# A change to a kernel

A Trainium2 kernel in raw Bass. Each change is traced through the code before it is run; then its result is given, and at the end why.

## The inputs

From the reference program:

~~~python
D_MODEL = 1024
BATCH = 1
SEQ = 1024
DEPTH = 1
DEC_BATCH = 8
DEC_SEQ = 4
PAST_LEN = 256
PAGE_SIZE = 128
H_M = 4
DH_M = 128
W_M = H_M * DH_M
CHUNK = 64
F_BIAS_LO = 3.0
F_BIAS_HI = 6.0
H_D = 4
DQK_D = 64
DV_D = 2 * DQK_D
W_D = H_D * DV_D
Q_BLOCK = 128
D_FF = 2816
CONV_W = 3
EPS = 1e-6
IN_SIZES = (W_M, W_M, W_M, W_M, 2 * H_M, H_D * 2 * DQK_D, H_D * 2 * DQK_D, W_D, D_MODEL, D_MODEL)
D_IN = 4 * W_M + 2 * H_M + 2 * H_D * 2 * DQK_D + W_D + 2 * D_MODEL
kernel_name = 'hybrid_mlstm_diffattn_convffn_step'
~~~

The reference program's inputs, by name, type and shape:

~~~text
x_prompt: float32 [1, 1024, 1024]
x_sample: float32 [8, 4, 1024]
c_prompt: float32 [1, 1024]
c_sample: float32 [8, 1024]
cache_k: float32 [1, 20, 128, 4, 128]
cache_v: float32 [1, 20, 128, 4, 128]
page_table: int32 [8, 2]
state_C: float32 [1, 8, 4, 128, 128]
state_n: float32 [1, 8, 4, 128]
state_m: float32 [1, 8, 4]
state_conv: float32 [1, 8, 2, 2816]
w_ada: float32 [1, 1024, 6144]
b_ada: float32 [1, 6144]
g_pre_mix: float32 [1, 1024]
g_post_mix: float32 [1, 1024]
w_in: float32 [1, 1024, 5640]
b_if: float32 [1, 8]
g_mlstm: float32 [1, 512]
lambda_q1: float32 [1, 64]
lambda_k1: float32 [1, 64]
lambda_q2: float32 [1, 64]
lambda_k2: float32 [1, 64]
g_diff: float32 [1, 512]
w_proj_m: float32 [1, 512, 1024]
w_proj_d: float32 [1, 512, 1024]
w_out: float32 [1, 1024, 1024]
g_pre_ffn: float32 [1, 1024]
g_post_ffn: float32 [1, 1024]
w_up: float32 [1, 1024, 5632]
conv_w: float32 [1, 3, 2816]
conv_b: float32 [1, 2816]
w_down: float32 [1, 2816, 1024]
~~~

## The kernel

This version passes the check below. Parts that the changes do not touch are left out, as marked.

~~~python
import math
from contextlib import ExitStack
import concourse.bass as bass
from concourse import mybir
from concourse.alu_op_type import AluOpType as ALU
ACT = mybir.ActivationFunctionType
F32 = mybir.dt.float32
F32R = mybir.dt.float32r
I32 = mybir.dt.int32
AX_X = mybir.AxisListType.X
P = 128
D_MODEL, SEQ, DEC_B, DEC_T, PAST, PAGE = 1024, 1024, 8, 4, 256, 128
H, DH, DQK, D_FF, CONV_W = 4, 128, 64, 2816, 3
W_MIX = H * DH
D_IN = 4 * W_MIX + 2 * H + 3 * W_MIX + 2 * D_MODEL
# ... lines 16 to 18 left out
TS = DEC_B * DEC_T
T = SEQ + TS
NTB, TB = 3, T // 3
KT = D_MODEL // P
NCH = SEQ // P
NTT = NCH + 1
# ... lines 25 to 28 left out
ADA_CHUNKS = 6 * D_MODEL // NC_
TOK_C = TS + 1
# ... lines 31 to 40 left out
def build(nc, ins, outs):
    I, O = ins, outs
# ... lines 43 to 58 left out
    GATES = scratch("gate_scratch", (2, TOK_C, D_MODEL))
# ... lines 60 to 66 left out
    X1 = scratch("x1_scratch", (T, D_MODEL))
# ... lines 68 to 102 left out
        def wait(self, engine, name):
            engine.wait_ge(self.sem, self.at[name])
    def load_chunk(sp, slot, src, kt, split_before=None):
# ... lines 106 to 121 left out
        order = products(kt)
# ... lines 123 to 185 left out
    def of_tokens(which, t):
        A = ada_t[:, which]
        return A[:, :, TS:TS + 1].broadcast_to((P, KT, P)) if t < NCH else A[:, :, 0:TS]
    def transposed_banks(b, r):
        return ps[:, b:b + 2, :].rearrange("p b (k n) -> p b k n", k=4)[:, :, :, 0:r]
    with ExitStack() as scope:
# ... lines 192 to 197 left out
        sb("arena", [P, XS * D_MODEL + D_FF + D_MODEL])
        def at(name, first, shape, dt=F32):
            return nc.alloc_sbuf_tensor_at(name, shape, dt, offset=arena_at + 4 * first)
        x_in = at("x_in", 0, [P, XS, D_MODEL])
        ffrows = at("ff_rows", XS * D_MODEL, [20, D_FF])
        c_rows = at("c_rows", XS * D_MODEL + D_FF, [NCOND, D_MODEL])
# ... lines 204 to 218 left out
        sq = sb("sq", [P, D_MODEL], mybir.dt.bfloat16)
        st = sb("st", [P, NTT, 3])
# ... lines 221 to 240 left out
        order = [(p, q) for q in range(4) for p in (0, 1)]
# ... lines 242 to 249 left out
        def ada_cols(n):
            p, q = order[n]
            return w_cols(I["w_ada"][0], p * D_MODEL + q * NC_)
        def load_ada(eng, n):
            eng.dma_start(w_ada[:, n % WS, :].rearrange("p (k n) -> p k n", k=KT), ada_cols(n)).then_inc(s_wada[n % WS], 16)
        with nc.Block() as block:
            @block.gpsimd
            def _(pool):
# ... lines 258 to 268 left out
                def x_rstd(t):
                    r = tile_rows(t)
                    pool.wait_ge(s_xv, t + 1)
                    pool.tensor_tensor(st[0:r, t, 2:3], st[0:r, t, 1:2], minus_half[0:r, 0:1], ALU.pow).then_inc(s_xr, 1)
# ... lines 273 to 299 left out
                pool.dma_start(b_if[:, 0:1], I["b_if"][0, 0:H].unsqueeze(1).broadcast_to((H, NCH)).unsqueeze(2))\
                    .then_inc(s_rl, 16)
                pool.dma_start(b_if[:, 1:2], I["b_if"][0, H:2 * H].unsqueeze(1).broadcast_to((H, NCH)).unsqueeze(2))\
                    .then_inc(s_rl, 16)
                pool.dma_start(m_in[1][:], I["state_m"][0].rearrange("b h -> h b").unsqueeze(2)).then_inc(s_rl, 16)
# ... lines 305 to 314 left out
                pool.dma_start(ENDS[0].unsqueeze(1), f_sum[0][:, P - 1:P]).then_inc(s_ends, 16)
                pool.dma_start(ENDS[1].unsqueeze(1), a_max[0][:, P - 1:P]).then_inc(s_ends, 16)
# ... lines 317 to 322 left out
                pool.dma_start(m_in[0][:], ENDS[2].unsqueeze(1)).then_inc(s_mrun, 16)
                pool.dma_start(O["m_prompt"][0, 0].unsqueeze(1), m_run[:, NCH:NCH + 1]).then_inc(s_rst, 16)
# ... lines 325 to 327 left out
                pool.dma_start(ENDS[3].unsqueeze(1), rows[0][:, Q_INTER, P - 1:P]).then_inc(s_rst, 16)
                pool.dma_start(DECD[0].unsqueeze(1), rows[1][:, Q_INTER, DEC_T - 1:DEC_T]).then_inc(s_rst, 16)
                pool.dma_start(O["m_sample"][0].rearrange("b h -> h b").unsqueeze(2), m_t[1][:, DEC_T - 1:DEC_T]).then_inc(s_rst, 16)
                pool.wait_ge(s_rst, 96)
            @block.sync
            def _(sp):
# ... lines 334 to 353 left out
                def gate_store(g):
                    sp.wait_ge(s_grow, g + 1)
                    sp.dma_start(GATES[g // 4, :, g % 4 * NC_:(g % 4 + 1) * NC_], gate_row[:, g % 4, :]).then_inc(s_gst[g % 4], 16)
# ... lines 357 to 370 left out
            def _(act):
# ... lines 372 to 383 left out
                def x_square(t):
# ... lines 385 to 388 left out
                    act.activation(sq[0:r, :], x_in[0:r, s, :], ACT.Square, accum_out=st[0:r, t, 0:1]).then_inc(s_xss, 1)
# ... lines 390 to 469 left out
            def _(dve):
                dve.memset(c_t[:], 0.0).then_inc(s_czero, 1)
                dve.memset(ones[:], 1.0).then_inc(s_czero, 1)
                def x_stat(t):
                    r = tile_rows(t)
                    dve.wait_ge(s_xss, t + 1)
                    dve.tensor_scalar(st[0:r, t, 1:2], st[0:r, t, 0:1], 1.0 / D_MODEL, EPS, ALU.mult, ALU.add).then_inc(s_xv, 1)
                def x_scale(t):
                    r, s = tile_rows(t), t % XS
                    dve.wait_ge(s_xr, t + 1)
                    dve.tensor_scalar(x_in[0:r, s, :], x_in[0:r, s, :], st[0:r, t, 2:3], None, ALU.mult).then_inc(s_xs, 1)
# ... lines 481 to 756 left out
    SCALE_M = DH ** -0.5
    PV1 = DH + 1
# ... lines 759 to 761 left out
    with ExitStack() as scope:
# ... lines 763 to 769 left out
        mix = sb("mix", [P, 2, NCH, DH])
# ... lines 771 to 781 left out
        with nc.Block() as block:
            @block.sync
            def _(sp):
# ... lines 785 to 794 left out
                sp.dma_start(decay_p[:], ENDS[3].unsqueeze(0).broadcast_to((P, H * NCH))).then_inc(n_rows, 16)
                load_chunk(sp, 0, w_cols(I["w_in"][0], 2 * NC_), KT, MZ0 + 1)
                for u in range(UNITS):
# ... lines 798 to 801 left out
                    if i == 2:
                        sp.wait_ge(tr_free, fills_before(NCH * h + 1) - 1)
                        for dst, src in ((O["k_prompt"], k_tok), (O["v_prompt"], v_tok)):
# ... lines 805 to 885 left out
            def _(dve):
                def out_rows(u):
                    dve.wait_ge(a_pv, u + 1)
                    dve.tensor_scalar(mix[:, u // NCH % 2, u % NCH, :], ps[:, BO, 0:DH], stat[:, u % 2, 2:3], None, ALU.mult).then_inc(a_out, 1)
                def norm(h):
                    dve.wait_ge(a_sq, NCH * (h + 1))
                    q = ssq[:, h % 2]
                    dve.tensor_scalar(q[:, 0, :], q[:, 0, :], 1.0 / DH, EPS, ALU.mult, ALU.add).then_inc(a_ms, 1)
                    dve.wait_ge(o_rstd, h + 1)
                    dve.tensor_tensor(mix[:, h % 2], mix[:, h % 2], q[:, 1, :].unsqueeze(2).broadcast_to((P, NCH, DH)),
# ... lines 896 to 903 left out
                for u in range(UNITS):
# ... lines 905 to 910 left out
                    dve.tensor_tensor(diag, diag, mask_q[:].unsqueeze(1).broadcast_to((P, 2, P)), ALU.add).then_inc(a_max_, 1)
# ... lines 912 to 938 left out
            def _(pe):
# ... lines 940 to 985 left out
                for u in range(UNITS):
# ... lines 987 to 1008 left out
                    for c in range(i + 1):
                        mm = pe.matmul(ps[:, BO, 0:DH], p_t[:, c, :], v_tok[:, c, :], start=(c == 0), stop=(c == i))
# ... lines 1011 to 1020 left out
    PE_STEPS = (["tok", "s_m", "num1"] + [("kt", 0)] + [x for b in B8[1:] for x in (("sc", b - 1), ("kt", b))] + [("sc", DEC_B - 1)]
                + ["pt", "pv", "o_cols", ("ct", 0)] + [x for b in B8[1:] for x in (("cq", b - 1), ("ct", b))] + [("cq", DEC_B - 1)]
                + ["n_new", ("cu", 0), "h_cols", ("cu", 1)])
# ... lines 1024 to 1068 left out
        order = products(KT)
# ... lines 1070 to 1086 left out
    with ExitStack() as scope:
# ... lines 1088 to 1101 left out
        mv_tok = sb("mv_tok", [P, PV1])
# ... lines 1103 to 1124 left out
        num1 = sb("num1", [P, PV1])
# ... lines 1126 to 1130 left out
        with nc.Block() as block:
            @block.sync
            def _(sp):
# ... lines 1134 to 1137 left out
                sp.dma_start(table[:], I["page_table"].rearrange("b g -> (b g)").unsqueeze(0)).then_inc(d_tables, 16)
# ... lines 1139 to 1157 left out
                for h in range(H):
                    for name, rows in (("k_sample", ks_tok), ("v_sample", vs_tok)):
                        sp.dma_start(O[name][0].rearrange("b t h d -> (b t) h d")[:, h, :], rows[quad(h), :]).then_inc(d_st, 16)
                for n in range(2):
                    until((AT_H, DEC_TILES)[n])
                    for b in (HALF_B * n + 1, HALF_B * n + 3):
                        dvs.wait(sp, ("ca", b, H - 1))
                        sp.dma_start(O["C_sample"][0, b - 1:b + 1].rearrange("b h v d -> v (b h) d"), C[:, b - 1:b + 1, :, :]).then_inc(d_st, 16)
                for h in range(H):
                    sp.dma_start(O["n_sample"][0][:, h, :], n8[TS * h:TS * h + DEC_B, :]).then_inc(d_st, 16)
# ... lines 1168 to 1181 left out
            def _(act):
                act.dma_start(colq[:], ROWD.rearrange("q h t -> (h t) q").unsqueeze(2)).then_inc(d_small, 16)
                for h in range(H):
                    act.dma_start(g_bc[quad(h), :], ROWD[Q_G, h:h + 1, :].broadcast_to((TS, TS))).then_inc(d_small, 16)
                act.dma_start(dec_bc[:], DECD[0].rearrange("(h b) -> h b", h=H).unsqueeze(0).broadcast_to((P, H, DEC_B))).then_inc(d_small, 16)
                for h in range(H):
                    rows = I["state_n"][0][:, h, :]
                    act.dma_start(dec8[TS * h:TS * h + DEC_B, :], DECD[0, DEC_B * h:DEC_B * (h + 1)].unsqueeze(1)).then_inc(d_small, 16)
                    act.dma_start(n_tok[quad(h), :], rows.unsqueeze(1).broadcast_to((DEC_B, DEC_T, P))).then_inc(d_small, 16)
# ... lines 1191 to 1206 left out
                for n, (dst, nm, scale) in enumerate(((ks_tok[:], "tok_k", 1.0), (vs_tok[:], "tok_v", 1.0), (mk_tok[:], "tok_mk", SCALE_M),
                                                      (mv_tok[:, 0:DH], "tok_mv", 1.0))):
# ... lines 1209 to 1241 left out
                acs.done(act.activation(junk[:], num1[:, 0:DH], ACT.Square, accum_out=nq[:, 1:2]), "sq_h")
                until(DEC_TILES + 1)
            @block.vector
            def _(dve):
# ... lines 1246 to 1249 left out
                dvs.done(dve.memset(mv_tok[:, DH:PV1], 1.0), "one")
# ... lines 1251 to 1264 left out
                dvs.done(dve.tensor_copy(num1[:], ps[:, 5, 0:PV1]), "num1")
# ... lines 1266 to 1293 left out
                dvs.done(dve.tensor_scalar(o_s[:, 1:2], o_s[:, 0:1], 1.0 / DH, EPS, ALU.mult, ALU.add), "o_ms")
# ... lines 1295 to 1299 left out
                dvs.done(dve.tensor_tensor(kw, mk_tok[:].unsqueeze(1).broadcast_to((P, DEC_B, P)), wm[:].unsqueeze(2).broadcast_to((P, DEC_B, P)),
# ... lines 1301 to 1306 left out
                dvs.done(dve.scalar_tensor_tensor(out=num1[:, 0:DH], in0=ps[:, 2, 0:P], scalar=colq[:, Q_INTER:Q_INTER + 1], in1=num1[:, 0:DH],
                                                  op0=ALU.mult, op1=ALU.add), "num")
                dvs.wait(dve, "nqi")
                dvs.done(dve.tensor_tensor(nq[:, 0:1], nq[:, 0:1], num1[:, DH:PV1], ALU.add), "den")
# ... lines 1311 to 1317 left out
                dvs.done(dve.tensor_scalar(num1[:, 0:DH], num1[:, 0:DH], nq[:, 2:3], None, ALU.mult), "h")
# ... lines 1319 to 1327 left out
                dvs.done(dve.tensor_scalar(nq[:, 2:3], nq[:, 1:2], 1.0 / DH, EPS, ALU.mult, ALU.add), "ms")
                pos.wait(dve, "pow_h")
                dvs.done(dve.tensor_scalar(num1[:, 0:DH], num1[:, 0:DH], nq[:, 3:4], None, ALU.mult), "hn")
# ... lines 1331 to 1336 left out
                pes.wait(dve, "h_cols")
# ... lines 1338 to 1344 left out
            def _(pe):
# ... lines 1346 to 1371 left out
                for h in range(H):
                    mm = pe.matmul(ps[quad(h), 5, 0:PV1], w_s[quad(h), :], mv_tok[quad(h), :], start=True, stop=True, skip_group_check=True)
# ... lines 1374 to 1448 left out
                def state_updates(n):
                    for h in range(H):
                        mm = pe.matmul(ps[:, h, :], mv_tok[quad(h), 0:DH], kw[quad(h), HALF_B * n:HALF_B * (n + 1), :], start=True, stop=True)
# ... lines 1452 to 1457 left out
                pes.done(pe.transpose(ps[:, 4, 0:P], num1[:, 0:DH], ident[:]), "h_cols")
# ... lines 1459 to 1464 left out
    NPE_STEPS = ([("kT", 0), ("vT", 0), ("s", 0)]
# ... lines 1466 to 1468 left out
    NACT_STEPS = ([("v", 0), ("d", 0), ("v", 1), ("d", 1)]
                  + [x for c in CH for x in (([("v", c + 1), ("d", c + 1)] if 1 <= c < NCH - 1 else [])
                                             + (OPEN[0:4] if c == 0 else []) + [("sq", c)] + (OPEN[4:8] if c == 0 else []))]
                  + ["c_out"])
    NDVE_STEPS = (["ones", ("kw", 0), ("w", 0)]
                  + [x for c in CH for x in (([("kw", c + 1)] if c + 1 < NCH else [])
                                             + [("st", c), ("neg", c), ("abs", c), ("floor", c), ("rec", c), ("h", c)]
# ... lines 1476 to 1481 left out
    npe, nac, ndv, npo = (Steps("n_pe", NPE_STEPS), Steps("n_act", NACT_STEPS), Steps("n_dve", NDVE_STEPS),
# ... lines 1483 to 1494 left out
    n_st = sem("n_st")
    with ExitStack() as scope:
        cur[0] = scope
        LS = 3
        mq, mk, mv = (sb(f"z_m{x}", [P, LS, H, P]) for x in "qkv")
        g_bc = sb("g_chunk", [P, LS, H, P])
        i_bc = sb("i_chunk", [P, LS, H, P])
        gate_out_t = sb("gate_out_t", [P, 2, TB])
        sb("unused", [P, (BRANCH_AT - nc.sbuf_base) // 4])
        assert nc.sbuf_base == BRANCH_AT
        sb("branch_home", [P, H + 2, SEQ])
        mo_g, br_d = branch[:, 0:H], branch[:, H:H + 2]
        k_w = sb("k_w", [P, 2, H, P])
        v_1 = sb("v_1", [P, 2, H, PV1])
        w_t = sb("w_t", [P, 2, H, P])
        den = sb("den", [P, 2, 4, H])
        mix = sb("mix_m", [P, 2, H, DH])
        c_dec = sb("c_dec", [P, H, PV1])
        sqj = sb("sq_m", [P, H, DH])
        c_st = sb("c_st", [P, 2, H, PV1])
        c_out = sqj
        BK, BV, BS, BN, BC, BO, BG = 0, 1, 2, 3, 5, 1, 7
        def col(q, c):
            return rows_t[:, q, :].rearrange("p (h c) -> p h c", h=H)[:, :, c]
        def over(ap, n):
            return ap.unsqueeze(2).broadcast_to((P, H, n))
        def flat(ap):
            return ap.rearrange("p h k -> p (h k)")
        def bank4(b):
            return ps[:, b, :].rearrange("p (h k) -> p h k", h=H)
        def pair_banks(b, n):
            return ps[:, b:b + 2, 0:2 * PV1].rearrange("p g (h v) -> p g h v", h=2)[:, :, :, 0:n]
        def by_pair(ap):
            return ap.rearrange("p (g h) v -> p g h v", g=2)
        with nc.Block() as block:
            @block.sync
            def _(sp):
                def load(c):
                    s = c % LS
                    for dst, z in ((mk, Z_MK), (mv, Z_MV), (mq, Z_MQ)):
                        sp.dma_start(dst[:, s], ZT[z:z + H, :, c * P:(c + 1) * P].rearrange("h p t -> p h t")).then_inc(n_l[s], 16)
                    for dst, q in ((g_bc, Q_G), (i_bc, Q_INTER)):
                        sp.dma_start(dst[:, s], ROWS[q, :, c * P:(c + 1) * P].unsqueeze(0).broadcast_to((P, H, P))).then_inc(n_l[s], 16)
                def gates(t):
                    gate_out(sp, t - 1, gate_out_t[:, (t - 1) % 2, :])
                    gate_weights(sp, t)
                until = counted(gates, DEC_TILES + 1)
                load(0)
                load(1)
                for h in range(H):
                    sp.dma_start(mo_g[:, h], ZT[Z_MO + h, :, 0:SEQ]).then_inc(n_mo, 16)
                load(2)
                until(M_TILE0 + 1)
                for h in range(2):
                    sp.dma_start(br_d[:, h], BRANCH[h]).then_inc(n_br[h], 16)
                for c in CH:
                    until(AT_NUM[c])
                    if c + LS < NCH:
# ... lines 1553 to 1562 stand in the diff
                    sp.wait_ge(n_br[i], 16)
            @block.gpsimd
            def _(pool):
                def exponents(c):
                    s = c % LS
                    pool.wait_ge(n_l[s], 80 * (c // LS + 1))
                    npo.done(pool.tensor_tensor(g_bc[:, s], mask_s[:].unsqueeze(1).broadcast_to((P, H, P)), g_bc[:, s], ALU.subtract), ("neg", c))
                    npo.wait(pool, ("neg", c))
                    npo.done(pool.tensor_tensor(g_bc[:, s], g_bc[:, s], over(col(Q_A, c), P), ALU.add), ("nega", c))
                def state_query(c):
                    npo.done(pool.tensor_tensor(i_bc[:, c % LS], i_bc[:, c % LS], mq[:, c % LS], ALU.mult), ("qi", c))
                exponents(0)
                exponents(1)
                state_query(1)
                for c in CH:
                    if c + 1 < NCH:
                        ndv.wait(pool, ("st", c))
                        npo.done(pool.tensor_tensor(c_dec[:], c_st[:, 1 - c % 2], decay_p[:].rearrange("p (h c) -> p h c", h=H)[:, :, c + 1]
                                                    .unsqueeze(2).broadcast_to((P, H, PV1)), ALU.mult), ("cd", c + 1))
                    ndv.wait(pool, ("ms", c))
                    npo.done(pool.tensor_tensor(den[:, c % 2, 3, :], den[:, c % 2, 2, :], minus_half[:, 0:H], ALU.pow), ("pow", c))
                    if c + 2 < NCH:
                        exponents(c + 2)
                        state_query(c + 2)
            @block.scalar
            def _(act):
                def gates(t):
                    act.wait_ge(tile_done, TILEG + t)
                    act.wait_ge(gate_stored[(t - 1) % 2], 16 * ((t - 1) // 2))
                    act.activation(gate_out_t[:, (t - 1) % 2, :], ps[:, BG, 0:TB], ACT.Sigmoid).then_inc(gate_evac, 1)
                    n = behind(t)
                    if n is not None:
                        split_hi(act, n % 2, loads_of(n), TILEG + t - 1)
                until = counted(gates, DEC_TILES + 1)
                def out_gates(h):
                    act.wait_ge(n_mo, 16 * H)
                    nac.done(act.activation(mo_g[:, h], mo_g[:, h], ACT.Sigmoid), ("mo", h))
                    nac.wait(act, ("mo", h))
                    nac.done(act.activation(mo_g[:, h], mo_g[:, h], ACT.Copy, scale=gain_t[:, h:h + 1]), ("mog", h))
                def prepare(c):
                    s = c % 2
                    npe.wait(act, ("vT", c))
                    ndv.wait(act, "ones")
                    if c >= 2:
                        npe.wait(act, ("cu", c - 2))
                    nac.done(act.activation(v_1[:, s, :, 0:DH], bank4(BV), ACT.Copy), ("v", c))
                    npo.wait(act, ("nega", c))
                    nac.done(act.activation(flat(g_bc[:, c % LS]), flat(g_bc[:, c % LS]), ACT.Exp), ("d", c))
                until(M_TILE0 + 1)
                prepare(0)
                prepare(1)
                for c in CH:
                    s = c % 2
                    if 1 <= c < NCH - 1:
                        prepare(c + 1)
                    until(AT_NUM[c] + 1)
                    if c == 0:
                        out_gates(0)
                        out_gates(1)
                    ndv.wait(act, ("h", c))
                    if c:
                        ndv.wait(act, ("ssum", c - 1))
                    nac.done(act.activation(flat(sqj[:]), flat(mix[:, s]), ACT.Square), ("sq", c))
                    until(AT_TR[c] + 1)
                    if c == 0:
                        out_gates(2)
                        out_gates(3)
                    until(AT_NEXT[c] + 1)
# ... lines 1631 to 1636 stand in the diff
                def k_weighted(c):
                    npe.wait(dve, ("kT", c))
                    if c >= 2:
                        npe.wait(dve, ("cu", c - 2))
                    ndv.done(dve.tensor_tensor(k_w[:, c % 2], bank4(BK), over(col(Q_WEND, c), P), ALU.mult), ("kw", c))
                def weights(c):
                    npe.wait(dve, ("s", c))
                    nac.wait(dve, ("d", c))
                    if c >= 2:
                        npe.wait(dve, ("num", c - 2))
                    ndv.done(dve.scalar_tensor_tensor(out=flat(w_t[:, c % 2]), in0=ps[:, BS, :], scalar=SCALE_M,
                                                      in1=flat(g_bc[:, c % LS]), op0=ALU.mult, op1=ALU.mult), ("w", c))
                def out_cols(c):
                    npe.wait(dve, ("o_tr", c))
                    nac.wait(dve, ("mog", H - 1))
                    own = mo_g[:, :, c * P:(c + 1) * P]
                    ndv.done(dve.tensor_tensor(own, bank4(BO), own, ALU.mult), ("cols", c))
                def gates(t):
                    if behind(t) is not None:
                        split_lo(dve, behind(t) % 2, behind(t) + 1)
                until = counted(gates, DEC_TILES + 1)
                until(M_TILE0 + 1)
                k_weighted(0)
                weights(0)
                for c in CH:
                    s = c % 2
                    if c + 1 < NCH:
                        k_weighted(c + 1)
                    npe.wait(dve, ("cu", c))
                    if c:
                        npo.wait(dve, ("cd", c))
                        ndv.done(dve.tensor_tensor(by_pair(c_st[:, 1 - s]), by_pair(c_dec[:]), pair_banks(BC, PV1), ALU.add), ("st", c))
                    else:
                        ndv.done(dve.tensor_copy(by_pair(c_st[:, 1 - s]), pair_banks(BC, PV1)), ("st", c))
                    q = den[:, s]
                    dn = ps[:, BN:BN + 2, 0:2 * PV1].rearrange("p g (h v) -> p g h v", h=2)[:, :, :, DH]
                    if c >= 2:
                        ndv.wait(dve, ("hn", c - 2))
                        npe.wait(dve, ("o_tr", c - 2))
                    ndv.done(dve.tensor_scalar(q[:, 0, :].rearrange("p (g h) -> p g h", g=2), dn, -1.0, None, ALU.mult), ("neg", c))
                    ndv.wait(dve, ("neg", c))
                    ndv.done(dve.tensor_tensor(q[:, 0, :].rearrange("p (g h) -> p g h", g=2), dn,
                                               q[:, 0, :].rearrange("p (g h) -> p g h", g=2), ALU.max), ("abs", c))
                    ndv.wait(dve, ("abs", c))
                    ndv.done(dve.tensor_tensor(q[:, 0, :], q[:, 0, :], col(Q_EMT, c), ALU.max), ("floor", c))
                    ndv.wait(dve, ("floor", c))
                    ndv.done(dve.reciprocal(q[:, 1, :], q[:, 0, :]), ("rec", c))
                    ndv.wait(dve, ("rec", c))
                    ndv.done(dve.tensor_tensor(by_pair(mix[:, s]), pair_banks(BN, DH),
                                               by_pair(over(q[:, 1, :], DH)), ALU.mult), ("h", c))
                    if c + 1 < NCH:
                        weights(c + 1)
                    if c:
                        out_cols(c - 1)
                    nac.wait(dve, ("sq", c))
                    ndv.done(dve.reduce_sum(q[:, 2, :], sqj[:], AX_X), ("ssum", c))
                    ndv.wait(dve, ("ssum", c))
                    ndv.done(dve.tensor_scalar(q[:, 2, :], q[:, 2, :], 1.0 / DH, EPS, ALU.mult, ALU.add), ("ms", c))
                    npo.wait(dve, ("pow", c))
                    ndv.done(dve.tensor_tensor(mix[:, s], mix[:, s], over(q[:, 3, :], DH), ALU.mult), ("hn", c))
# ... lines 1697 to 1700 left out
            def _(pe):
                def prepare(c):
                    s = c % LS
                    pe.wait_ge(n_l[s], 80 * (c // LS + 1))
                    if c:
                        ndv.wait(pe, ("kw", c - 1))
# ... lines 1707 to 1709 left out
                    if c:
                        nac.wait(pe, ("v", c - 1))
                    if c >= 3:
                        ndv.wait(pe, ("cols", c - 3))
# ... lines 1714 to 1716 left out
                    if c:
                        ndv.wait(pe, ("w", c - 1))
# ... lines 1719 to 1721 left out
                def out_tr(c):
                    ndv.wait(pe, ("hn", c))
                    nac.wait(pe, ("v", min(c + 2, NCH - 1)))
                    if c:
                        ndv.wait(pe, ("cols", c - 1))
# ... lines 1727 to 1729 left out
                def pair(b, h):
                    return ps[:, b + h // 2, h % 2 * PV1:h % 2 * PV1 + PV1]
# ... lines 1732 to 1737 left out
                for c in CH:
# ... lines 1739 to 1742 left out
                    nac.wait(pe, ("v", c))
                    ndv.wait(pe, ("w", c))
                    if c:
                        ndv.wait(pe, ("h", c - 1))
                        npo.wait(pe, ("qi", c))
                    for h in range(H):
                        mm = pe.matmul(pair(BN, h), w_t[:, s, h], v_1[:, s, h], start=True, stop=(c == 0))
                        if c:
                            mm = pe.matmul(pair(BN, h), i_bc[:, c % LS, h], c_st[:, s, h], start=False, stop=True)
                    npe.done(mm, ("num", c))
                    ndv.wait(pe, ("kw", c))
                    if c:
                        ndv.wait(pe, ("st", c - 1))
# ... lines 1756 to 1763 left out
                for h in range(H):
                    tr = pe.transpose(ps[:, BK, h * P:(h + 1) * P], c_st[:, NCH % 2, h, 0:DH], ident[:])
# ... lines 1766 to 1774 left out
    OUT_CHUNKS = D_MODEL // NC_
# ... lines 1776 to 1782 left out
        return ap.rearrange("p (b t) -> p b t", b=NTB)
    def up_chunk(i, half):
        return w_cols(I["w_up"][0], half * D_FF + NC_ * i)
    def x_rows(t):
        return I["x_prompt"][0, t * P:(t + 1) * P, :] if t < NCH else I["x_sample"].rearrange("b t d -> (b t) d")
    def x1_rows(t):
        return X1[t * P:t * P + tile_rows(t), :]
    mg_hi = nc.alloc_sbuf_tensor_at("mg_hi", [P, KT, T], F32R, offset=M_AT)
    mg_lo = nc.alloc_sbuf_tensor_at("mg_lo", [P, KT, T], F32R, offset=BRANCH_AT)
    YS = 3
    xw_hi = nc.alloc_sbuf_tensor_at("w_out_hi", [P, 2, CW], F32R, offset=acts_hi_at)
    xw_lo = nc.alloc_sbuf_tensor_at("w_out_lo", [P, 2, CW], F32R, offset=acts_hi_at + 8 * CW)
    yr = nc.alloc_sbuf_tensor_at("yr_mix", [P, YS, D_MODEL], F32, offset=acts_lo_at)
    xr = nc.alloc_sbuf_tensor_at("xr_mix", [P, 2, D_MODEL], F32, offset=acts_lo_at + 4 * YS * D_MODEL)
    hs = nc.alloc_sbuf_tensor_at("hs", [P, 2, D_MODEL], F32, offset=acts_lo_at + 4 * (YS + 2) * D_MODEL)
    sqr = nc.alloc_sbuf_tensor_at("sqr_mix", [P, D_MODEL], mybir.dt.bfloat16, offset=acts_lo_at + 4 * (YS + 4) * D_MODEL)
    gain_loaded = sem("gain_loaded")
    xr_loaded = [sem("xr_loaded0"), sem("xr_loaded1")]
    yr_ss, yr_v, yr_rstd = sem("yr_ss"), sem("yr_v"), sem("yr_rstd")
    yr_g, yr_x = sem("yr_g"), sem("yr_x")
    yr_stored = [sem(f"yr_stored{s}") for s in range(YS)]
    h_ss, h_v, h_rstd = sem("h_ss"), sem("h_v"), sem("h_rstd")
    h_s, h_tp, h_m = sem("h_scaled"), sem("h_tp"), sem("h_mul")
    h_aff, h_hi, h_lo = sem("h_shifted"), sem("h_hi"), sem("h_lo")
    def first_token(t):
        return t * P if t < NCH else T - P
    def token_rows(t):
        return slice(0, P) if t < NCH else slice(P - TS, P)
    def cols_of(t):
        return slice(t * P, t * P + tile_rows(t))
    with ExitStack() as scope:
        cur[0] = scope
        sb("merged_home", [P, 2 * KT * T])
        h_a = nc.alloc_sbuf_tensor_at("h_a", [P, 2, KT, P], F32, offset=nc.sbuf_base)
        gate = [sb("gate_m", [P, T]), sb("gate_d", [P, T])]
        gain = sb("gain_mix", [P, 2, D_MODEL])
        stats = sb("stats_mix", [P, NTT, 6])
        BH = 6
        def y_banks(t):
            return ps[token_rows(t), 2 * (t % 3):2 * (t % 3) + 2, :]
        def halves(ap):
            return ap.rearrange("p (b n) -> p b n", b=2)
        def stat(t, i):
            return stats[token_rows(t), t, i:i + 1]
        with nc.Block() as block:
            @block.sync
            def _(sp):
                def gate_load(k):
                    if k:
                        sp.wait_ge(merged_lo, k)
                    sp.dma_start(gate[0][:], ZT[Z_GM + k]).then_inc(gate_loaded[0], 16)
                    if k:
                        sp.wait_ge(merged_sum, k)
                    sp.dma_start(gate[1][:], ZT[Z_GD + k]).then_inc(gate_loaded[1], 16)
                for h in range(2, H):
                    sp.dma_start(branch[:, H + h], BRANCH[h]).then_inc(n_br[h % 2], 16)
                gate_load(0)
                for g in range(2):
                    src = (I["w_proj_m"][0], I["w_proj_d"][0])[g].rearrange("(k p) n -> p k n", p=P)
                    load_chunk(sp, g, src[:, :, WP:2 * WP], W_MIX // P, PROJ0 + g + 1)
                sp.dma_start(gain[:, 0, :], GATES[0, TS:TS + 1, :].broadcast_to((P, D_MODEL))).then_inc(gain_loaded, 16)
                sp.dma_start(gain[P - TS:P, 1, :], GATES[0, 0:TS, :]).then_inc(gain_loaded, 16)
                for k in range(1, KT):
                    gate_load(k)
                    if k == 4:
                        load_chunk(sp, 0, w_cols(I["w_out"][0], 0), KT, OUT0 - 1)
                    if k == 5:
                        load_chunk(sp, 1, w_cols(I["w_out"][0], NC_), KT, OUT0)
                for c in range(2, OUT_CHUNKS):
                    load_chunk(sp, c % 2, w_cols(I["w_out"][0], c * NC_), KT, OUT0 + c - 1)
                def x_load(t):
                    sp.dma_start(xr[token_rows(t), t % 2, :], x_rows(t)).then_inc(xr_loaded[t % 2], 16)
                sp.wait_ge(tile_done, TILE5)
                x_load(0)
                x_load(1)
                for half in range(2):
                    load_chunk(sp, half, up_chunk(0, half), KT, FFN0 - 1 + half)
                for t in range(NTT):
                    sp.wait_ge(yr_x, t + 1)
                    sp.dma_start(x1_rows(t), yr[token_rows(t), t % YS, :]).then_inc(yr_stored[t % YS], 16)
                    if t + 2 < NTT:
                        x_load(t + 2)
                sp.wait_ge(n_st, 16 * (H + 1))
                for s in range(YS):
                    sp.wait_ge(yr_stored[s], 16 * (NTT // YS))
            @block.gpsimd
            def _(pool):
                def h_shift(t):
                    r = tile_rows(t)
                    pool.wait_ge(h_m, t + 1)
                    pool.tensor_tensor(h_a[:, t % 2, :, 0:r], h_a[:, t % 2, :, 0:r], of_tokens(3, t), ALU.add).then_inc(h_aff, 1)
                for t in range(NTT):
                    half = minus_half[token_rows(t), 0:1]
                    pool.wait_ge(yr_v, t + 1)
                    pool.tensor_tensor(stat(t, 2), stat(t, 1), half, ALU.pow).then_inc(yr_rstd, 1)
                    pool.wait_ge(yr_rstd, t + 1)
                    if t:
                        h_shift(t - 1)
                        pool.wait_ge(h_aff, t)
                    pool.wait_ge(h_v, t + 1)
                    pool.tensor_tensor(stat(t, 5), stat(t, 4), half, ALU.pow).then_inc(h_rstd, 1)
                    pool.wait_ge(h_rstd, t + 1)
                h_shift(NTT - 1)
            @block.scalar
            def _(act):
                act.activation(acts_hi[:, :, SEQ:T], branch_s[:], ACT.Copy).then_inc(samples_hi, 1)
                for k in range(KT):
                    if k == H:
                        split_hi(act, 1, loads_of(PROJ0 + 1), TILE4)
                    if k >= H + 2:
                        act.wait_ge(n_br[k % 2], 32)
                    act.activation(acts_hi[:, k, 0:SEQ], branch[:, k], ACT.Copy).then_inc(samples_hi, 1)
                for k in range(KT):
                    if k in (3, 7):
                        n = PROJ0 + 2 if k == 3 else OUT0
                        split_hi(act, 0, loads_of(n), TILE4 + 2 * k + 1)
                        split_hi(act, 1, loads_of(n + 1), TILE4 + 2 * k + 2)
                    act.wait_ge(merged_sum, k + 1)
                    act.activation(mg_hi[:, k, :], gate[0][:], ACT.Copy).then_inc(merged_hi, 1)
                for c in range(2, OUT_CHUNKS):
                    act.wait_ge(w_loaded[c % 2], loads_of(OUT0 + c))
                    act.activation(xw_hi[:, c - 2, :], w_raw[:, c % 2, :], ACT.Copy).then_inc(w_hi_ready, 1)
                def y_square(t):
                    act.wait_ge(tile_done, TILE5 + HALF_OF[t, 1])
                    if t:
                        act.wait_ge(h_ss, t)
                    act.activation(halves(sqr[token_rows(t)]), y_banks(t), ACT.Square, accum_out=stat(t, 0)).then_inc(yr_ss, 1)
                def h_square(t):
                    act.wait_ge(yr_x, t + 1)
                    act.wait_ge(yr_ss, t + 1)
                    act.activation(sqr[token_rows(t)], yr[token_rows(t), t % YS, :], ACT.Square, accum_out=stat(t, 3)).then_inc(h_ss, 1)
                def h_scale(t):
                    act.wait_ge(h_rstd, t + 1)
                    if t >= 2:
                        act.wait_ge(h_tp, t - 1)
                    act.activation(hs[token_rows(t), t % 2, :], yr[token_rows(t), t % YS, :], ACT.Copy, scale=stat(t, 5)).then_inc(h_s, 1)
                def h_up(t):
                    act.wait_ge(h_aff, t + 1)
                    act.activation(mg_hi[:, :, cols_of(t)], h_a[:, t % 2, :, 0:tile_rows(t)], ACT.Copy).then_inc(h_hi, 1)
                for t in range(NTT):
                    if t == NTT - 1:
                        split_hi(act, 0, loads_of(FFN0), TILE5 + HALF_OF[t, 0])
# ... lines 1925 to 1932 left out
            def _(dve):
# ... lines 1934 to 1962 left out
                dve.wait_ge(gain_loaded, 32)
                def y_stat(t):
                    dve.wait_ge(yr_ss, t + 1)
                    dve.tensor_scalar(stat(t, 1), stat(t, 0), 1.0 / D_MODEL, EPS, ALU.mult, ALU.add).then_inc(yr_v, 1)
                def y_out(t):
# ... lines 1968 to 1973 left out
                    dve.scalar_tensor_tensor(out=halves(y), in0=y_banks(t), scalar=stat(t, 2), in1=halves(gain[r, t // NCH, :]),
# ... lines 1975 to 1978 left out
                def h_stat(t):
                    dve.wait_ge(h_ss, t + 1)
                    dve.tensor_scalar(stat(t, 4), stat(t, 3), 1.0 / D_MODEL, EPS, ALU.mult, ALU.add).then_inc(h_v, 1)
# ... lines 1982 to 1993 left out
                        split_lo(dve, 0, FFN0 + 1)
                    y_stat(t)
                    if t:
                        h_mul(t - 1)
                    y_out(t)
                    h_stat(t)
                    if t:
                        h_low(t - 1)
                h_mul(NTT - 1)
                h_low(NTT - 1)
                split_lo(dve, 1, FFN0 + 2)
            @block.tensor
            def _(pe):
                for k in range(KT):
                    for g in range(2):
                        pe.wait_ge(w_lo_ready, PROJ0 + 2 * (k // 4) + g + 1)
                        if k:
                            pe.wait_ge(gated[g], k)
                        gemm_tile(pe, g, W_MIX // P, WP, k % 4, acts_hi[:, 4 * g:4 * g + 4, :],
                                  acts_lo[:, 4 * g:4 * g + 4, :], 3 * g, samples_lo if k == 0 else None, 2 + 4 * g)
                def y_part(t, bank, cols, whi, wlo, ks):
                    c0 = first_token(t)
                    for k in ks:
                        for n, (wi, ai) in enumerate(((0, 0), (1, 0), (0, 1))):
                            w = (whi, wlo)[wi].rearrange("p s (k n) -> p s k n", k=KT)[:, :, k, :]
                            mm = pe.matmul(ps[:, bank, cols].rearrange("p (s n) -> p s n", n=NC_), (mg_hi, mg_lo)[ai][:, k, c0:c0 + P], w,
                                           start=(k == 0 and n == 0), stop=(k == KT - 1 and n == 2), skip_group_check=True)
                    return mm
                def chunk_part(t, c, ks):
                    return y_part(t, 2 * t, slice(c * NC_, (c + 1) * NC_), w_hi[:, c:c + 1, :], w_lo[:, c:c + 1, :], ks)
                def half_tile(t, hf):
                    w = ((w_hi, w_lo), (xw_hi, xw_lo))[hf]
                    y_part(t, 2 * (t % 3) + hf, slice(0, 2 * NC_), w[0][:], w[1][:], range(KT)).then_inc(tile_done, 1)
                pe.wait_ge(w_lo_ready, OUT0 + 1)
                pe.wait_ge(gated[0], KT)
                pe.wait_ge(merged_lo, KT - 1)
                for t in range(2):
                    chunk_part(t, 0, range(KT - 1))
                pe.wait_ge(merged_lo, KT)
                for t in range(2):
                    chunk_part(t, 0, (KT - 1,))
                pe.wait_ge(w_lo_ready, OUT0 + 2)
                for t in range(2):
                    chunk_part(t, 1, range(KT)).then_inc(tile_done, 1)
                pe.wait_ge(w_lo_ready, OUT0 + 4)
                pe.wait_ge(gated[1], KT)
                for t in range(2):
                    half_tile(t, 1)
                def h_cols(t):
                    r, rows = tile_rows(t), token_rows(t)
                    pe.wait_ge(h_s, t + 1)
                    if t:
                        pe.wait_ge(h_m, t)
                    for k in range(KT):
                        tr = pe.transpose(ps[:, BH + k // 4, k % 4 * P:k % 4 * P + r], hs[rows, t % 2, k * P:(k + 1) * P], ident[rows, rows])
                    tr.then_inc(h_tp, 1)
                for t in range(2, NTT):
# ... lines 2051 to 2060 stand in the diff
                    for n, (k, wi, ai) in enumerate(order):
                        mm = pe.matmul(ps[:, 3 * j + b, 0:TB], w[wi][:, k, j * P:(j + 1) * P], (mg_hi, mg_lo)[ai][:, k, b * TB:(b + 1) * TB],
                                       start=(n == 0), stop=(n == len(order) - 1))
                    return mm
                pe.wait_ge(w_lo_ready, FFN0 + 1)
                pe.wait_ge(yr_g, NTT - 2)
                pe.wait_ge(h_lo, 6)
                up_part(0, 0)
                up_part(0, 1)
                h_cols(NTT - 1)
                pe.wait_ge(yr_g, NTT)
                up_part(1, 0)
                up_part(1, 1)
                pe.wait_ge(h_lo, NTT)
                for j in range(2):
                    up_part(j, 2).then_inc(tile_done, 1)
    def y_out_rows(t):
        return O["y_prompt"][0, t * P:(t + 1) * P, :] if t < NCH else O["y_sample"].rearrange("b t d -> (b t) d")
    NPAIR = FT // 2
    a_evac = sem("a_evac")
    a_state = sem("a_state")
    a_kept = sem("a_kept")
    f_conv = sem("f_conv")
    f_gelu = sem("f_gelu")
    f_mul = sem("f_mul")
    g_hi_s, g_lo_s = sem("g_hi"), sem("g_lo")
    fg_loaded, lv_tp, lv_rows, lv_stored = sem("fg_loaded"), sem("lv_tp"), sem("lv_rows"), sem("lv_stored")
    FX = ((0, 1), (1, 4), (4, NCH), (NCH, NTT))
    fx_loaded = [sem(f"fx_loaded{g}") for g in range(len(FX))]
    fy_ss, fy_v, fy_rstd, fy_g, fy_x = sem("fy_ss"), sem("fy_v"), sem("fy_rstd"), sem("fy_g"), sem("fy_x")
    fy_stored = [sem(f"fy_stored{s}") for s in range(4)]
    FY = len(fy_stored)
    f_add = sem("f_add")
    TAIL = CONV_W - 1
    AX = TAIL + SEQ + DEC_B * (TAIL + DEC_T)
    with ExitStack() as outer:
        cur[0] = outer
        low = [acts_hi_at]
        def below(name, shape, dt=F32):
            t = nc.alloc_sbuf_tensor_at(name, shape, dt, offset=low[0])
            low[0] += (4 * math.prod(shape[1:]) + 31) // 32 * 32
            assert low[0] <= M_AT
            return t
        f_t = below("f_t", [P, KT, T])
        last_vals = below("last_vals", [P, FT, TAIL * (1 + DEC_B)])
        with ExitStack() as scope:
            cur[0] = scope
            sb("h2_home", [P, 2 * KT * T])
            g_hi = below("g_hi_t", [P, 2, T], F32R)
            g_lo = below("g_lo_t", [P, 2, T], F32R)
            a_ext = [below("a_ext0", [P, AX]), sb("a_ext1", [P, AX])]
            conv = [sb(f"conv{j}", [P, AX]) for j in range(2)]
            f_gain = below("f_gain", [P, 2, D_MODEL])
            f_stats = sb("f_stats", [P, NTT, 3])
            fx = nc.alloc_sbuf_tensor_at("fx", [P, NTT, D_MODEL], F32, offset=M_AT)
            fy = nc.alloc_sbuf_tensor_at("fy", [P, FY, D_MODEL], F32, offset=M_AT + 4 * NTT * D_MODEL)
            lv = nc.alloc_sbuf_tensor_at("lv", [P, KT * P], F32, offset=M_AT + 4 * (NTT + FY) * D_MODEL)
            f_sq = nc.alloc_sbuf_tensor_at("f_sq", [P, D_MODEL], mybir.dt.bfloat16, offset=M_AT + 4 * (NTT + FY + 1) * D_MODEL)
# ... lines 2119 to 2136 left out
            with nc.Block() as block:
                @block.sync
                def _(sp):
                    sp.dma_start(f_gain[:, 0, :], GATES[1, TS:TS + 1, :].broadcast_to((P, D_MODEL))).then_inc(fg_loaded, 16)
                    sp.dma_start(f_gain[P - TS:P, 1, :], GATES[1, 0:TS, :]).then_inc(fg_loaded, 16)
# ... lines 2142 to 2156 left out
                    for q in range(3):
                        (r, n), c = lv_group(q), LV_F * P * q
                        sp.dma_start(O["conv_prompt"][0, 0][:, c:c + n], lv[r.start:r.start + TAIL, 0:n]).then_inc(lv_stored, 16)
                        sp.dma_start(O["conv_sample"][0].rearrange("b w f -> (b w) f")[:, c:c + n],
# ... lines 2161 to 2251 left out
                def _(dve):
# ... lines 2253 to 2318 left out
                    def y_stat(t):
                        dve.wait_ge(fy_ss, t + 1)
                        dve.tensor_scalar(f_stat(t, 1), f_stat(t, 0), 1.0 / D_MODEL, EPS, ALU.mult, ALU.add).then_inc(fy_v, 1)
# ... lines 2322 to 2339 left out
                def _(pe):
                    def down(i, slot, left, counts):
                        pe.wait_ge(g_lo_s, 4 * i + 4)
                        for k in range(KT):
# ... lines 2344 to 2347 left out
                            gemm_tile(pe, slot, 2, D_MODEL, k, g_hi, g_lo, 3 * (k % 2))
# ... lines 2349 to 2407 left out
_OUTS = [
    ("y_prompt", (1, SEQ, D_MODEL)), ("y_sample", (DEC_B, DEC_T, D_MODEL)),
    ("k_prompt", (1, 1, SEQ, H, 2 * DQK)), ("v_prompt", (1, 1, SEQ, H, DH)),
    ("C_prompt", (1, 1, H, DH, DH)), ("n_prompt", (1, 1, H, DH)), ("m_prompt", (1, 1, H)),
    ("conv_prompt", (1, 1, CONV_W - 1, D_FF)),
    ("k_sample", (1, DEC_B, DEC_T, H, 2 * DQK)), ("v_sample", (1, DEC_B, DEC_T, H, DH)),
    ("C_sample", (1, DEC_B, H, DH, DH)), ("n_sample", (1, DEC_B, H, DH)), ("m_sample", (1, DEC_B, H)),
    ("conv_sample", (1, DEC_B, CONV_W - 1, D_FF)),
]
def kernel(**inputs):
# ... lines 2418 to 2423 left out
    for name, a in inputs.items():
        a = _np.ascontiguousarray(a)
        arrays[f"in_{name}"] = a
        ins[name] = nc.dram_tensor(f"in_{name}", a.shape, _mybir.dt.from_np(a.dtype), kind="ExternalInput").ap()
    for name, shape in _OUTS:
        outs[name] = nc.dram_tensor(f"out_{name}", shape, F32, kind="ExternalOutput").ap()
# ... lines 2430 to 2432 left out
~~~

## The check

Each version is built for the chip and then run in the instruction-level simulator with its race detector on. The run must end, and the outputs must be finite and agree with the reference within bounds. A version can fail by a data race, a semaphore race, a deadlock, NaN or inf, wrong values, a read of memory that it has not written, or a refusal by the build. The simulator fills memory that was never written with NaN and refuses most reads of bytes that still belong to an earlier tile. The race detector takes semaphore waits and drains, with what follows from them, as order. Queue order serves between TensorE's matmuls and transposes, except in the row-tile case below; on another engine it does not order a compute instruction's write after an earlier compute instruction's read, whatever the distance. It also counts as data races, when nothing orders them, two engines on one PSUM bank and 32-partition quadrant, reads included; two matmuls from different row tiles of one tiling mode into one bank and quadrant; and two Pool instructions in which different Q7 cores both read or both write the same 16 partitions, the cores being counted from each operand's start partition. A wait on an engine's compute instruction covers its earlier compute instructions. Most reads of SBUF or PSUM bytes last written under another tensor's name are refused, padding included.

## Change 1, to the kernel above

~~~diff
--- before.py
+++ after.py
@@ -1553,10 +1553,6 @@
                         npe.wait(sp, ("num", c))
                         load(c + LS)
                     until(AT_NEXT[c])
-                nac.wait(sp, "c_out")
-                for h in range(H):
-                    sp.dma_start(O["C_prompt"][0, 0, h], c_out[:, h]).then_inc(n_st, 16)
-                sp.dma_start(O["n_prompt"][0, 0].rearrange("h d -> d h").unsqueeze(2), c_st[:, NCH % 2, :, DH:PV1]).then_inc(n_st, 16)
                 until(GATE_TILES + 1)
                 for i in range(2):
                     sp.wait_ge(gate_stored[i], 8 * GATE_TILES)
@@ -1631,6 +1627,11 @@
                 npe.wait(act, "c_tr")
                 nac.done(act.activation(c_out[:], bank4(BK), ACT.Copy), "c_out")
                 until(GATE_TILES + 1)
+                nac.wait(act, "c_out")
+                ndv.wait(act, ("st", NCH - 1))
+                for h in range(H):
+                    act.dma_start(O["C_prompt"][0, 0, h], c_out[:, h]).then_inc(n_st, 16)
+                act.dma_start(O["n_prompt"][0, 0].rearrange("h d -> d h").unsqueeze(2), c_st[:, NCH % 2, :, DH:PV1]).then_inc(n_st, 16)
             @block.vector
             def _(dve):
                 ndv.done(dve.memset(v_1[:, :, :, DH:PV1], 1.0), "ones")
@@ -2051,10 +2052,11 @@
                     if t >= 3:
                         pe.wait_ge(yr_g, t - 2)
                     half_tile(t, 0)
+                    if t < 4:
+                        h_cols(t - 2)
                     half_tile(t, 1)
-                    if t == 2:
-                        h_cols(0)
-                    h_cols(t - 1)
+                    if t >= 3:
+                        h_cols(t - 1)
                 def up_part(j, b):
                     w = [x[:, 0, :].rearrange("p (k n) -> p k n", k=KT) for x in (w_hi, w_lo)]
                     order = products(KT)
~~~

### Trace

1. The diff, hunk by hunk.
 - Sync loses the wait on "c_out", four `C_prompt` stores of `c_out` (the buffer `sqj`) and one `n_prompt` store of `c_st[:, NCH % 2, :, DH:PV1]`. Semaphore: `n_st`.
 - Scalar gains, after `until(GATE_TILES + 1)`, waits on "c_out" and ("st", 7), and the same five DMAs.
 - TensorE: `h_cols(0)` moves between the two halves of tile 2, `h_cols(1)` between the two halves of tile 3, and `h_cols(t - 1)` now runs only for t >= 3. Banks 0 to 5 (y) and 6, 7 (`BH`); semaphores `h_s`, `h_m`, `h_tp`, `tile_done`.

2. Are the sources ready when Scalar issues the stores? `c_out` is written by `nac.done(act.activation(c_out[:], bank4(BK), ACT.Copy), "c_out")`, and `nac.wait(act, "c_out")` follows before the DMAs. `c_st[:, 0]` is last written by ("st", 7), since s = 1 gives 1 - s = 0. The new `ndv.wait` names that step. DMA may be issued from the ACT queue, both ends are SBUF and DRAM, and there is no cast. The data read is complete and of the right shape.

3. Does the count hold? `n_st` gets 16 * 5 = 80, and `sp.wait_ge(n_st, 16 * (H + 1))` in the mixing block waits for 80. It is the full sum of all increments, so the change of issuer leaves its meaning alone. That closes the semaphore question.

4. Who next writes the bytes that the stores read? Layout from `BRANCH_AT`, in bytes per partition: `branch_home` 6 * 1024 * 4 = 24576; `k_w` 4096 to 28672; `v_1` 2 * 4 * 129 * 4 = 4128 to 32800; `w_t` 4096 to 36896; `den` 128 to 37024; `mix_m` 4096 to 41120; `c_dec` 2064, rounded to 2080, to 43200; `sqj` 2048 to 45248; `c_st` 4128 to 49376.

5. The mixing scope: `merged_home` is 2 * 8 * 1056 * 4 = 67584 bytes. `mg_hi` lies at `M_AT` and `mg_lo` at `BRANCH_AT`, each 33792 bytes, so the home evidently covers both and ends at `BRANCH_AT` + 33792. Then `gate_m` reaches 38016, `gate_d` 42240, and `gain_mix` spans 42240 to 50432. `gain[:, 0, :]` is 42240 to 46336. It covers all of `sqj` (43200 to 45248) and the start of `c_st[:, 0]`. The `n_prompt` columns start at 45760, 46276, 46792 and 47308; the first two meet `gain[:, 0]`, the others meet `gain[P - TS:P, 1, :]` on partitions 96 to 127.

6. What orders the gain loads after the stores? The loads are `sp.dma_start(gain[:, 0, :], GATES[0, TS:TS + 1, :]...)` and its partner. Ahead of them Sync issues two branch loads, `gate_load(0)` (no wait at k = 0) and two `load_chunk` calls, whose wait names a weight split (`PROJ0 + g + 1`). The only wait on `n_st` comes at the end of that Sync program, after the gain loads and the X1 stores. The Scalar program of the old block does not wait on `n_st` either; it ends with the DMAs just issued.

7. Did the removed block supply an order? Before, stores and gain loads both stood on the Sync queue, stores first. The Trainium skill's DMA page says of one queue of one engine that once a later descriptor completes an earlier one has finished reading, so a later write there stands behind the earlier read far better than one from another queue. It also says SP and ACT own different rows, between which the SDMA engines round-robin, and that nothing but the completion semaphore orders such transfers. After the change the reader is on the ACT row and the writer on the SP row.

8. Could the block boundary close it? Blocks here carry explicit DMA waits at their ends: `pool.wait_ge(s_rst, 96)`, `sp.wait_ge(gate_stored[i], 8 * GATE_TILES)`, `sp.wait_ge(n_br[i], 16)`. These suggest that the boundary joins engines but not DMAs in flight. No printed line makes it drain the ACT queue. The boundary gives order for the issue of the stores, not for their completion.

9. Can the moved `h_cols(0)` deadlock? It waits for `h_s` >= 1. `y_square(0)` needs tile 0's second half, done before the loop, then come `y_stat(0)`, pow, `y_out(0)`, `h_square(0)`, pow and `h_scale(0)`. None of the printed waits needs half (2, 1). The order in Scalar's loop is left out (1925 to 1932); `y_square(2)`, which needs half (2, 1), would have to stand ahead of `h_scale(0)` to close a cycle.

10. Tile 3: `half_tile(3, 0)` waits for `yr_g` >= 1, so `y_out(0)` has freed banks 0 and 1. `h_cols(1)` needs `h_s` >= 2 and `h_m` >= 1. `y_out(1)` stands after `h_mul(0)` on VectorE, and that needs `h_tp` >= 1, already given at tile 2. Half (2, 1) is also done, so even an early `y_square(2)` does not block. Then `h_cols(2)` follows half (3, 1), as before. Tiles 4 to 8 give `h_cols(3)` to `h_cols(7)`, and `h_cols(8)` stands later. Every index comes once and in order.

11. Banks and buffers of the move: tile 2 uses banks 4 and 5, tile 3 banks 0 and 1, transposes 6 and 7, so no group is split inside a bank. `h_a` overlaps `gate_m` and `gate_d`, but TensorE waited `merged_lo` >= 8 and `gated[1]` >= 8 before the loop, and `h_mul(0)` follows `h_tp`. `h_up(0)` writes `mg_hi` columns 0 to 127, while tiles 2 and 3 read 256 to 511. The last tile reads from column 928, and `h_up(7)` follows `h_cols(7)`, after tile 8's predecessors' order is unchanged.

12. Correction to step 11: at t = 8 `h_cols(7)` is issued after both halves of tile 8, so `h_up(7)` cannot touch columns 928 to 1023 before their read. This place closes.

13. Weighing: the TensorE reorder shows no fault in the printed lines. The store move leaves SBUF reads of `sqj` and `c_st` by ACT-queue DMAs with no wait before Sync-queue DMAs write `gain_mix` into the same bytes. The forecast is a data race there; the doubt left is whether the block end covers DMAs in flight.

Verdict before the run: it fails with a data race (chance of passing: 23 in 100).

### Result

The version failed with a data race.

~~~text
RaceCondition: Single-core race (core 0)
WRITE(gain_mix) without proper synchronization with prior op READ(sq_m) that updates n_st to 16, but this WRITE only waited on n_st >= 0. Both are SDMA packets (numbered per (queue, engine) ring, over the whole run, in the order their producers registered them): prior is packets on HWDGE queue of Activation (qActDynamicHW) engines 0,1,2,3,4,5,6,7,8,9,10,11,12,13,14,15 (#53 on engine 0); current is packets on HWDGE queue of SP (qSPDynamicHW) engines 0,1,2,3,4,5,6,7,8,9,10,11,12,13,14,15 (#287 on engine 0): different DMA queues, and nothing but a waited semaphore orders packets across queues. Re [cut]
Prior Instruction I-7519 : ACT DMACopy wait:S[n_dve]>=87 out=[dt.float32@out_C_prompt_set:[[128, 128], [1, 128]]] in=[dt.float32@sq_m_set:[[512, 128], [1, 128]]] queue=qActDynamicHW mode=Copy oob_is_err=True cce_op=AluOpType.bypass single_packet=False ant_dge_precooked=True  update:S[n_st]+=16
Current Instruction I-8734 :  SP DMACopy out=[dt.float32@gain_mix_set:[[2048, 128], [1, 1024]]] in=[dt.float32@gate_scratch_set+32768:[[0, 128], [1, 1024]]] queue=qSPDynamicHW mode=Copy oob_is_err=True cce_op=AluOpType.bypass single_packet=False ant_dge_precooked=True  update:S[gain_loaded]+=16
~~~

## Trying a fix

Steps 5 to 7 found this. The message, cut after "Re", sets I-7519, Scalar's `c_out` store raising `n_st` to 16, against I-8734, Sync's `gain[:, 0, :]` load, which waited only for 0. Both gain loads need all five stores complete, hence `n_st` >= 80 before them.

~~~diff
--- before.py
+++ after.py
@@ -1842,4 +1842,5 @@
                     src = (I["w_proj_m"][0], I["w_proj_d"][0])[g].rearrange("(k p) n -> p k n", p=P)
                     load_chunk(sp, g, src[:, :, WP:2 * WP], W_MIX // P, PROJ0 + g + 1)
+                sp.wait_ge(n_st, 16 * (H + 1))
                 sp.dma_start(gain[:, 0, :], GATES[0, TS:TS + 1, :].broadcast_to((P, D_MODEL))).then_inc(gain_loaded, 16)
                 sp.dma_start(gain[P - TS:P, 1, :], GATES[0, 0:TS, :]).then_inc(gain_loaded, 16)
~~~

Five stores of 16 make 80, so the wait holds only when all have read `sqj` and `c_st`. It stands before both loads that write those bytes; `gate_d` ends at 42240, below `sqj`. The stores are issued in the previous block and need nothing from this one, so no cycle arises. The later wait on `n_st` stays, harmless. The remaining risk is the moved `h_cols`, whose Scalar loop order is partly left out. Chance of passing: 90 in 100.

The patched version passed the check.

The run confirms that the wait for 80 before both gain loads removes the race, and that the moved stores and `h_cols` calls pass together; it did not test them separately, nor was the patched version run on a chip. The patch cures the fault. Sync now holds the gain loads, and everything queued behind them, until the stores finish. The sentence that both gain loads need all five stores is too broad: by step 5 the first load meets the bytes of all five, while the second meets only those of the `n_prompt` store. The five share `n_st`, so 80 is still the count to wait for. The later `n_st` wait is now redundant.

## Why change 1 failed

Across DMA queues only a waited semaphore orders transfers, by the Trainium skill's DMA page. In the passing kernel the stores and the gain loads shared the SP queue, stores first. Within one ring of that queue a later packet's write comes after an earlier packet's read; the move to the ACT queue took that away. Nothing is ordered so across engines, and no printed line shows how the packets of the passing kernel were spread.

A chip could be harmed: the DMA page orders nothing between the SP and ACT rows, so `C_prompt` could receive gate values (not run).

The trace in hindsight. Steps 5 to 7 decided it and hold: the overlap of `sqj` and `c_st` with `gain_mix`, the missing `n_st` wait and the different queues. Step 5 infers the place of `merged_home` ("evidently covers both"), since `M_AT` is left out; the message bears out the race on the overlap of `sqj`. The overlap of `c_st` follows from the same sizes, but the printed message does not report it. Step 8 inferred that the block end does not cover DMAs in flight; the race report settles that for the ACT queue's stores here, in the checker. Step 9 rested on Scalar's left-out loop; the patched version keeps the `h_cols` order and passed, so that doubt is settled in the simulator.

To carry over. When a DMA store moves to another issuing queue, find the next writes of its source bytes, under any tensor name and in later blocks too, and check that each is ordered after the store's reads of those bytes, for example by a wait on the store's full semaphore count, or, for a DMA, by its packets standing behind those reads in the same ring.
